# Hybrid layer stack: SSD, product-key experts, gated recurrence, attention and FFNs

A Trainium2 kernel in Tile, and a series of changes to it. Each change is traced through the code, then its result is given.

The kernel runs 256 tokens through a chain of blocks, and its weights stream through `wsp` as 128 x 1024 tiles that `pump_split` divides into a high float32r part and a low remainder. For these tiles TensorE multiplies high by high, high by low and low by high; its results land in PSUM banks of the tags `acc`, `tr` and `sm`, which VectorE and ScalarE evacuate. Each `tick` runs the posts that are due and then steps the generators added by `add_side`, so side work is issued between the weight tiles of the main loop. In the expert block `g_side` produces gate values for four tokens at a time and `u_post` produces activated rows two at a time; both meet in `Hact`, where `ust["J"]` counts rows done and `ust["T"]` counts columns done, and whichever comes second multiplies. Tile tracks the tiles that each instruction reads and writes and supplies the waits between engines.

## The inputs

The reference program's inputs, by name, type and shape:

~~~text
x: float32 [1, 256, 1024]
meta_tokens: float32 [16, 1024]
g_mix: float32 [1, 1024]
w_in: float32 [1, 1024, 5656]
conv_ssd_w: float32 [1, 4, 2560]
conv_ssd_b: float32 [1, 2560]
dt_bias: float32 [1, 24]
a_log: float32 [1, 24]
d_skip: float32 [1, 24]
ssd_norm_w: float32 [1, 1536]
conv_sc_w: float32 [1, 3, 512]
w_out: float32 [1, 2048, 1024]
g_ffn: float32 [1, 1024]
w_q: float32 [1, 1024, 2048]
sub_keys: float32 [1, 8, 2, 128, 128]
expert_u: float32 [1, 16384, 1024]
expert_v: float32 [1, 16384, 1024]
g_final: float32 [1024]
hg_norm_2: float32 [1, 1024]
hg_w_in_2: float32 [1, 1024, 4096]
hg_lb_logits_2: float32 [2, 1024]
hg_out_norm_2: float32 [1, 128]
hg_w_out_2: float32 [1, 1024, 1024]
kv_norm_2: float32 [1024]
w_kv_2: float32 [1024, 256]
attn_norm_2: float32 [1, 1024]
attn_w_q_2: float32 [1, 1024, 1024]
attn_sinks_2: float32 [1, 16]
attn_w_o_2: float32 [1, 1024, 1024]
ffn_norm_2: float32 [2, 1024]
ffn_w_up_2: float32 [2, 1024, 5632]
ffn_conv_w_2: float32 [2, 3, 2816]
ffn_conv_b_2: float32 [2, 2816]
ffn_w_down_2: float32 [2, 2816, 1024]
final_norm_2: float32 [1024]
~~~

## The kernel

This version passes the check below. Parts that the changes do not touch are left out, as marked.

~~~python
import numpy as np
from contextlib import ExitStack
import concourse.bass as bass
import concourse.tile as tile
from concourse import mybir
import concourse._compat as _compat
def _quiet(msg, *args, **kwargs):
    pass
_compat.warn_once_per_call_stack = _quiet
_compat.log.warn_once_per_call_stack = _quiet
try:
    bass.log.warn_once_per_call_stack = _quiet
except Exception:
    pass
F = mybir.dt.float32
FR = mybir.dt.float32r
U32 = mybir.dt.uint32
AF = mybir.ActivationFunctionType
OP = mybir.AluOpType
AX = mybir.AxisListType
EPS = 1e-6
BIG = 1e30
NFF = 22
T0 = 16
_C = {}
def _consts():
    cols, off = [], 0
    def put(name, arr):
        nonlocal off
        arr = np.asarray(arr, np.float32).reshape(128, -1)
        _C[name] = (off, arr.shape[1])
        cols.append(arr)
        off += arr.shape[1]
# ... lines 34 to 52 left out
_P = {}
# ... lines 54 to 59 left out
_R = {"dt_bias": (0, 24), "a_log": (24, 24), "d_skip": (48, 24), "sinks": (72, 16)}
def layout(inp):
    g = {k: np.asarray(v) for k, v in inp.items()}
    def A(w, c0):
        w = w[:, c0:c0 + 128]
        return w.reshape(-1, 128, 128).transpose(1, 0, 2).reshape(128, -1)
    def Bc(w, c0, q):
        return w[q * 256:(q + 1) * 256, c0:c0 + 512].reshape(2, 128, 512).transpose(1, 0, 2).reshape(128, 1024)
# ... lines 68 to 118 left out
    def cols(x):
        return x.reshape(-1, 128).T
    pv = np.zeros((128, _po), np.float32)
    def put(n, arr):
        c0, wd = _P[n]
        pv[:, c0:c0 + wd] = arr.reshape(128, wd)
    put("ssd_norm", cols(g["ssd_norm_w"][0]))
    put("hg_out_norm", cols(g["hg_out_norm_2"][0]))
    def reord(x):
        x = x.reshape(-1, 20, 128)
        return np.concatenate([x[:, 12:16], x[:, 16:20], x[:, :12]], 1).transpose(2, 1, 0)
# ... lines 130 to 146 left out
GAINS = ("g_mix", "g_ffn", "g_final", "hg_norm", "ffn_norm0", "kv_norm", "attn_norm", "ffn_norm1",
         "final_norm")
def build(tc, a, out, dbg=None):
# ... lines 150 to 152 left out
    with top:
        const = top.enter_context(tc.tile_pool(name="const", bufs=1))
        wsp = top.enter_context(tc.tile_pool(name="wsp", bufs=3))
        ps = top.enter_context(tc.tile_pool(name="ps", bufs=2, space=bass.MemoryType.PSUM))
        dram = top.enter_context(tc.tile_pool(name="dram", bufs=1, space=bass.MemoryType.DRAM))
        small = top.enter_context(tc.tile_pool(name="small", bufs=2))
        top.enter_context(tc.manual_schedule())
        V, S, PE, SP = nc.vector, nc.scalar, nc.tensor, nc.sync
        def mm(o, l, r, start, stop_):
            PE.matmul(o, l, r, start=start, stop=stop_)
        def bank(tag):
            return ps.tile([128, 512], F, name=tag, tag=tag, bufs=4 if tag == "acc" else 2)
        def tt(o, x, y, op):
            V.tensor_tensor(out=o, in0=x, in1=y, op=op)
        def ts(o, x, s1, s2, op0, op1=None):
            if op1 is None:
                V.tensor_scalar(o, x, s1, None, op0=op0)
            else:
                V.tensor_scalar(o, x, s1, s2, op0=op0, op1=op1)
        def stt(o, x, s, y, op0, op1):
            V.scalar_tensor_tensor(o, x, s, y, op0=op0, op1=op1)
        def act(o, i, f, **kw):
            S.activation(o, i, f, **kw)
        def bcast_rows(ap, off, n):
            return bass.AP(tensor=ap.tensor, offset=ap.offset + off, ap=[[0, 128], [1, n]])
        def load_gain(pool, name):
            t = pool.tile([128, 1024], F, name="gain_" + name, bufs=1)
            SP.dma_start(t, bcast_rows(a["gains"], GAINS.index(name) * 1024, 1024))
            return t
        def dump(name, t):
            if name in dbg:
                SP.dma_start(dbg[name], t)
        p0 = ExitStack()
        hr = p0.enter_context(tc.tile_pool(name="hr", bufs=1))
        hres = hr.tile([128, 2, 1024], F, name="hres")
        wdh = hr.tile([128, 8, 24], FR, name="wdh")
        wdl = hr.tile([128, 8, 24], FR, name="wdl")
        for b in range(2):
            SP.dma_start(hres[:, b], a["x"][b * 128:(b + 1) * 128])
        xp = ExitStack()
        xpp = xp.enter_context(tc.tile_pool(name="xp", bufs=1))
        gmix = load_gain(xpp, "g_mix")
        cst = const.tile([128, _CST1], F, name="cst")
        SP.dma_start(cst, a["cst"][:, :_CST1])
        metat = xpp.tile([16, 1024], F, name="metat")
        SP.dma_start(metat, a["meta"])
        wdt = xpp.tile([128, 192], F, name="wdt")
        SP.dma_start(wdt, a["w_dt"].rearrange("p k c -> p (k c)"))
        pv = const.tile([128, _po], F, name="pv")
        rows = const.tile([128, 88], F, name="rows")
        def C(n):
            o_, w_ = _C[n]
            return cst[:, o_:o_ + w_] if o_ < _CST1 else cst2[:, o_ - _CST1:o_ - _CST1 + w_]
        def P(n):
            o_, w_ = _P[n]
            return pv[:, o_:o_ + w_]
        def R(n):
            o_, w_ = _R[n]
            return rows[:, o_:o_ + w_]
        ident, tri, ugt, iota = C("ident"), C("tri"), C("ugt"), C("iota")
        ones = const.tile([128, 128], F, name="ones")
        V.memset(ones, 1.0)
        xTh = const.tile([128, 8, 272], FR, name="xTh")
        xTl = const.tile([128, 8, 272], FR, name="xTl")
# ... lines 217 to 224 left out
        RAW, SA, HB = 3, 2, 3
        raws, hs, ls = {}, {}, {}
        def pump_dma():
            while st["dma"] < min(len(srcs), st["split"] + RAW):
                t = wsp.tile([128, 1024], F, name="raw", tag="raw", bufs=RAW)
                SP.dma_start(t, srcs[st["dma"]])
                raws[st["dma"]] = t
                st["dma"] += 1
        def pump_split():
            i = st["split"]
            if i >= len(srcs):
                return
            h = wsp.tile([128, 1024], FR, name="wh", tag="wh", bufs=HB)
            l = wsp.tile([128, 1024], FR, name="wl", tag="wl", bufs=HB)
            r = raws.pop(i)
            act(h, r, AF.Copy)
            tt(l, r, h.bitcast(F), OP.subtract)
            hs[i], ls[i] = h, l
            st["split"] += 1
            pump_dma()
        def pump():
            while st["split"] < min(len(srcs), st["n"] + SA + 1):
                pump_split()
        def wnext():
            pump()
            return take()
        def take():
            n = st["n"]
            st["n"] += 1
            return hs.pop(n), ls.pop(n)
        posts, sides = [], []
        def post(lag, fn):
            posts.append((st["done"] + lag, fn))
        def run_posts(force=False):
            while True:
                due = [p for p in posts if force or p[0] <= st["done"]]
                if not due:
                    return
                for p in due:
                    posts.remove(p)
                    p[1]()
        def add_side(gen, rate=1.0):
            sides.append([gen, rate, 0.0])
        def step_sides():
            for s in list(sides):
                s[2] += s[1]
                while s[2] >= 1.0:
                    s[2] -= 1.0
                    try:
                        next(s[0])
                    except StopIteration:
                        sides.remove(s)
                        break
        def tick():
            st["done"] += 1
            run_posts()
            step_sides()
        def drain():
            run_posts(True)
            while sides:
                step_sides()
                run_posts(True)
        def wait(cond):
            while not cond():
                yield
        def mm_a(o, hl, rh, rl, c0, n):
            h, l = (x.rearrange("p (k c) -> p k c", k=8) for x in hl)
            for k in range(8):
                mm(o, h[:, k], rh[:, k, c0:c0 + n], k == 0, False)
                mm(o, h[:, k], rl[:, k, c0:c0 + n], False, False)
            for k in range(8):
                mm(o, l[:, k], rh[:, k, c0:c0 + n], False, k == 7)
        def wa(o, rh, rl, c0, n):
            mm_a(o, wnext(), rh, rl, c0, n)
            tick()
        def mm_b(o, hl, xh, xl, k0, sl, first, last, nk=2):
            h, l = (x.rearrange("p (k c) -> p k c", k=nk) for x in hl)
            for j in range(nk):
                mm(o, xh[:, k0 + j, sl], h[:, j], first and j == 0, False)
                mm(o, xh[:, k0 + j, sl], l[:, j], False, False)
                mm(o, xl[:, k0 + j, sl], h[:, j], False, last and j == nk - 1)
        def wb(outs, xh, xl, k0, c0, first, last):
            hl = wnext()
            for t in range(2):
                mm_b(outs[t], hl, xh, xl, k0, slice(c0 + t * 128, c0 + t * 128 + 128), first, last)
            tick()
        def rstd_of(ssq, n, width, np_=128):
            v = small.tile([128, 16], F, name="rv")
            r = small.tile([128, 16], F, name="rr")
            v, r = v[:np_, :n], r[:np_, :n]
            ts(v, ssq, 1.0 / width, EPS, OP.mult, OP.add)
            V.reciprocal(v, v)
            act(r, v, AF.Sqrt)
            return r
        def squares(pool, x, ss, np_=128):
            s = pool.tile([128, 1024], F, name="sqs", bufs=1)
            act(s[:np_, :x.shape[-1]], x, AF.Square, accum_out=ss)
        def znorm(pool, x, r, gain, np_=128):
            z = pool.tile([128, 1024], F, name="xz")
            stt(z[:np_], x, r, gain[:np_], OP.mult, OP.mult)
            return z
        def tr_evac(z, h, l, c0, np_=128):
            for q in range(2):
                p = bank("tr").rearrange("p (k t) -> p k t", k=4)[:, :, :np_]
                for k in range(4):
                    PE.transpose(p[:, k], z[:np_, (4 * q + k) * 128:(4 * q + k + 1) * 128], ident[:np_, :np_])
                hh = h[:, 4 * q:4 * q + 4, c0:c0 + np_]
                act(hh, p, AF.Copy)
                tt(l[:, 4 * q:4 * q + 4, c0:c0 + np_], p, hh.bitcast(F), OP.subtract)
        def boundary(pool, res, fin, gain, h, l, head_cols, nh=3):
            fin(0)
            sums = []
            def rs(b, ss):
                if ss.shape[-1] > 1:
                    s1 = small.tile([128, 1], F, name="ss1")
                    tt(s1, ss[:, 0:1], ss[:, 1:2], OP.add)
                    ss = s1
                return rstd_of(ss, 1, 1024)
            r0 = rs(0, fin.ss(0))
            z0 = znorm(pool, res[:, 0], r0[:, 0:1], gain)
            fin.pe(1)
            pump_split()
# ... lines 347 to 349 left out
            tr_evac(z0, h, l, T0)
            z1 = znorm(pool, res[:, 1], r1[:, 0:1], gain)
            pump_split()
            outs = [bank("acc") for _ in range(nh)]
# ... lines 354 to 362 left out
        XC = (T0, T0 + 128, T0 + 256)
        class Fin:
            def __init__(self, pe, fin, ss):
                self.pe, self.fin, self.ss = pe, fin, ss
            def __call__(self, b):
                self.fin(b)
        def out_phase(pool, xh, xl, c0, ks, res):
            ssb = [small.tile([128, 2], F, name=f"ssb{b}") for b in range(2)]
# ... lines 371 to 374 left out
            def half(b, n, p):
                cc = slice(n * 512, n * 512 + 512)
                tt(res[:, b, cc], res[:, b, cc], p, OP.add)
                squares(pool, res[:, b, cc], ssb[b][:, n:n + 1])
            post(1, lambda: [half(b, 0, pp0[b]) for b in range(2)])
            pp1 = [bank("acc") for _ in range(2)]
# ... lines 381 to 384 left out
            def pe(b):
                for i, hl in enumerate(hls):
                    mm_b(pp1[b], hl, xh, xl, 2 * ks[nq - 3 + i], slice(c0 + b * 128, c0 + b * 128 + 128),
                         nq == 3 and i == 0, i == 2)
            pe(0)
            run_posts(True)
# ... lines 391 to 395 left out
        sxa = xp.enter_context(tc.tile_pool(name="sxa", bufs=2))
        ssx = [small.tile([128, 1], F, name=f"ssx{b}") for b in range(3)]
# ... lines 398 to 408 left out
        tr_evac(zm, xTh, xTl, 0, 16)
        act(wdh.rearrange("p k c -> p (k c)"), wdt, AF.Copy)
        tt(wdl.rearrange("p k c -> p (k c)"), wdt, wdh.rearrange("p k c -> p (k c)").bitcast(F), OP.subtract)
        pump()
        xp.close()
        p1 = ExitStack()
        m1 = p1.enter_context(tc.tile_pool(name="m1", bufs=1))
        p1b = ExitStack()
        m2 = p1b.enter_context(tc.tile_pool(name="m2", bufs=2))
        mixh = m1.tile([128, 16, 256], FR, name="mixh")
        mixl = m1.tile([128, 16, 256], FR, name="mixl")
        xbc = m1.tile([128, 20, 272], F, name="xbc")
        zsil = m1.tile([128, 2, 1536], F, name="zsil")
        dt = m1.tile([128, 3, 24], F, name="dt")
        aa = m1.tile([128, 3, 24], F, name="aa")
        ecs = m1.tile([128, 2, 24], F, name="ecs")
        eds = m1.tile([128, 2, 24], F, name="eds")
        etot = m1.tile([128, 24], F, name="etot")
        btok = m1.tile([128, 2, 512], F, name="btok")
        cbm = m1.tile([128, 2, 4, 128], F, name="cbm")
        xw = m1.tile([128, 2, 1536], F, name="xw")
        xdt = m1.tile([128, 2, 1536], F, name="xdt")
        yy = m1.tile([128, 2, 1536], F, name="yy")
# ... lines 432 to 435 left out
        def dt_side():
# ... lines 437 to 445 left out
            u = m1.tile([128, 3, 24], F, name="dtu")
            e = m1.tile([128, 3, 24], F, name="dte")
            zz = m1.tile([128, 3, 24], F, name="dtz")
            z2 = m1.tile([128, 3, 24], F, name="dtz2")
            q = m1.tile([128, 3, 24], F, name="dtq")
            ea = m1.tile([128, 24], F, name="ea")
            act(ea, R("a_log"), AF.Exp)
            tt(u, pdt3, R("dt_bias")[:, None, :].to_broadcast([128, 3, 24]), OP.add)
            ts(q, u, -1.0, None, OP.mult)
            tt(q, q, u, OP.max)
            act(e, q, AF.Exp, scale=-1.0)
            yield
            ts(q, e, 2.0, None, OP.add)
            V.reciprocal(zz.rearrange("p c h -> p (c h)"), q.rearrange("p c h -> p (c h)"))
            tt(zz, zz, e, OP.mult)
            tt(z2, zz, zz, OP.mult)
            ts(q, z2, 2.0 / 19, 2.0 / 17, OP.mult, OP.add)
            yield
            for n in (15, 13, 11, 9, 7, 5, 3, 1):
                tt(q, q, z2, OP.mult)
                ts(q, q, 2.0 / n, None, OP.add)
                if n in (11, 5):
                    yield
            tt(q, q, zz, OP.mult)
            V.memset(dt[:, 0], 0.0)
            stt(dt[:, 1:3], u[:, 1:3], 0.0, q[:, 1:3], OP.max, OP.add)
            stt(dt[:16, 0], u[:16, 0], 0.0, q[:16, 0], OP.max, OP.add)
            stt(aa, dt, -1.0, ea[:, None, :].to_broadcast([128, 3, 24]), OP.mult, OP.mult)
            pd = bank("sm")
            for c in range(2):
# ... lines 476 to 484 left out
        def ssd_group(g):
# ... lines 486 to 488 left out
            iB, iC, iX = g, 4 + g, 8 + 3 * g
            yield from wait(lambda: flag["dt"] and flag["x"] >= 5 * g + 4)
            pA = bank("tr")
            PE.transpose(pA[:16, :128], xbc[:, iB, :16], ident)
# ... lines 493 to 499 left out
            yield
            act(btok[:16, 0, g * 128:(g + 1) * 128], pA[:16, :128], AF.Copy)
            act(btok[:, 1, g * 128:(g + 1) * 128], pA[:, 128:256], AF.Copy)
            tt(hv(xw[:16, 0, cc]), hv(pB[:16, :384]), bc(dt[:, 0, hh], 16), OP.mult)
            tt(cbm[:, :, g], pC[:, :256].rearrange("p (c t) -> p c t", c=2),
               tri[:, None, :].to_broadcast([128, 2, 128]), OP.mult)
            def segm(c):
                r = []
                for hf in range(2):
                    m_ = m2.tile([128, 3, 128], F, name="segm")
                    for j in range(3):
                        h0 = g * 6 + hf * 3 + j
                        act(m_[:, j], ugt, AF.Copy, scale=aa[:, c + 1, h0:h0 + 1])
                    r.append(m_)
                return r
# ... lines 515 to 523 left out
            def segs(ms):
                r = []
                for hf in range(2):
                    p = bank("sm")
                    for j in range(3):
                        mm(p[:, j * 128:(j + 1) * 128], ms[hf][:, j], tri, True, True)
                    r.append(p)
                return r
# ... lines 532 to 534 left out
            def lts(pl):
                r = []
                for p in pl:
                    lt = m2.tile([128, 3, 128], F, name="lt")
                    act(lt, p[:, :384].rearrange("p (h t) -> p h t", h=3), AF.Exp)
                    r.append(lt)
                return r
# ... lines 542 to 546 left out
            def scores(c, lt):
                r = []
                for x in lt:
                    sc = m2.tile([128, 3, 128], F, name="sc", bufs=4)
                    tt(sc, x, cbm[:, c, g][:, None, :].to_broadcast([128, 3, 128]), OP.mult)
                    r.append(sc)
                return r
# ... lines 554 to 560 left out
            pr0 = m2.tile([128, 384], F, name="pr0")
            pr1 = m2.tile([128, 384], F, name="pr1")
            act(pr0, pS0[:, :384], AF.Copy)
            tt(hv(pr1), hv(pS0[:, :384]), bc(etot[:, hh]), OP.mult)
            tt(pr1, pr1, pS1[:, :384], OP.add)
            def ydiag(c, sc):
                p = bank("sm")
                for j in range(6):
                    h_ = g * 6 + j
                    mm(p[:, j * 64:(j + 1) * 64], sc[j // 3][:, j % 3],
                       xdt[:, c, h_ * 64:(h_ + 1) * 64], True, True)
                return p
# ... lines 573 to 579 left out
            for c, py, po in ((0, py0, po0), (1, py1, po1)):
                yt = m2.tile([128, 384], F, name="yt")
                tt(hv(yt), hv(po[:, :384]), bc(ecs[:, c, hh]), OP.mult)
                tt(yt, yt, yy[:, c, cc], OP.add)
                tt(yy[:, c, cc], yt, py[:, :384], OP.add)
                yield
            yield from wait(lambda: flag["z"] >= (384 * g + 383) // 512)
            ssg = small.tile([128, 2], F, name="ssg")
            for c in range(2):
                tt(yy[:, c, cc], yy[:, c, cc], zsil[:, c, cc], OP.mult)
                yt = m2.tile([128, 384], F, name="yt")
# ... lines 591 to 593 left out
            for c in range(2):
                act(yy[:, c, cc], yy[:, c, cc], AF.Copy, scale=r[:, c:c + 1])
            yield
            pF, pG = bank("tr"), bank("tr")
# ... lines 598 to 603 left out
            for j in range(3):
                p = (pF[:, :256], pF[:, 256:], pG[:, :256])[j]
                k = 3 * g + j
                gn = P("ssd_norm")[:, k:k + 1]
                act(mixh[:, k], p, AF.Copy, scale=gn)
                stt(mixl[:, k], p, gn, mixh[:, k].bitcast(F), OP.mult, OP.subtract)
            flag["g"] = g
        cw = P("conv_w").rearrange("p (c w) -> p c w", c=20)
        cb = P("conv_b")
        scwt = P("sc_w").rearrange("p (c w) -> p c w", c=4)
        def xbc_chunk(g, j):
# ... lines 615 to 617 left out
            def fn():
                t = xbc[:, c]
                act(t, pp, AF.Identity, scale=cw[:, c, 3:4], bias=cb[:, c:c + 1])
                for s in (1, 2, 3):
                    stt(t[:, s:], pp[:, :272 - s], cw[:, c, 3 - s:4 - s], t[:, s:], OP.mult, OP.add)
            def fn2():
                act(xbc[:, c], xbc[:, c], AF.Silu)
                flag["x"] = 5 * g + j
# ... lines 626 to 637 left out
                def fn():
                    for b in range(2):
                        act(zsil[:, b, n * 512:(n + 1) * 512], pp[b], AF.Silu)
                    flag["z"] = n
# ... lines 642 to 649 left out
        for i in range(4):
            pc = bank("acc")[:, :272]
            wa(pc, xTh, xTl, 0, 272)
            cs_ = m2.tile([128, 272], F, name="sccs")
            post(1, lambda pc=pc, cs_=cs_: act(cs_, pc, AF.Copy))
            px = bank("acc")[:, :272]
            wa(px, xTh, xTl, 0, 272)
            ac = m2.tile([128, 256], F, name="scac")
            def fn(px=px, cs_=cs_, ac=ac, i=i):
                tt(cs_, px, cs_, OP.mult)
                ts(ac, cs_[:, 16:272], scwt[:, i, 2:3], None, OP.mult)
                stt(ac, cs_[:, 15:271], scwt[:, i, 1:2], ac, OP.mult, OP.add)
                stt(ac, cs_[:, 14:270], scwt[:, i, 0:1], ac, OP.mult, OP.add)
            post(1, fn)
            pb = bank("acc")[:, :256]
            wa(pb, xTh, xTl, T0, 256)
            def fn(pb=pb, ac=ac, i=i):
                tt(ac, pb, ac, OP.mult)
                act(mixh[:, 12 + i], ac, AF.Copy)
            post(1, fn)
            post(2, lambda ac=ac, i=i: tt(mixl[:, 12 + i], ac, mixh[:, 12 + i].bitcast(F), OP.subtract))
# ... lines 671 to 673 left out
        nzp = nz.enter_context(tc.tile_pool(name="nz", bufs=2))
# ... lines 675 to 680 left out
        hsp = dram.tile([128, 2, 1024], F, name="hsp")
# ... lines 682 to 684 left out
        hp = p2.enter_context(tc.tile_pool(name="hp", bufs=1))
        p2a = ExitStack()
        tp = p2a.enter_context(tc.tile_pool(name="tp", bufs=1))
        gp = p2a.enter_context(tc.tile_pool(name="gp", bufs=2))
        Hact = hp.tile([128, 128, 256], F, name="Hact")
        vh = tp.tile([128, 16, 16], F, name="vh")
        ih = tp.tile([128, 16, 16], U32, name="ih")
        ihf = tp.tile([128, 16, 16], F, name="ihf")
        idxT = tp.tile([128, 3, 256], F, name="idxT")
        ust = {"J": 0, "T": 0, "sc": -1, "topk": -1}
        def score(tb, c):
            return Hact[:, 96 + tb * 16 + c, 128:256]
        def q_post(c, pp, qs):
            def f1():
                act(qs[:, 128:384], pp, AF.Copy)
            def f2():
                p = bank("sm")[:, :256].rearrange("p (b k) -> p b k", b=2)
                for b in range(2):
                    mm(p[:, b], qs[:, 128 + b * 128:256 + b * 128], qs[:, :128], True, True)
                def f3():
                    for b in range(2):
                        act(score(b, c), p[:, b], AF.Copy)
                    ust["sc"] = c
                post(1, f3)
            post(1, f1)
            post(2, f2)
        def top16(vals, idxs, src, w, part):
            if part == 0:
                V.max(out=vals[:, 0:8], in_=src)
                V.max_index(out=idxs[:, 0:8], in_max=vals[:, 0:8], in_values=src)
                V.match_replace(out=w, in_to_replace=vals[:, 0:8], in_values=src, imm_value=-3.0e38)
            else:
                V.max(out=vals[:, 8:16], in_=w)
                V.max_index(out=idxs[:, 8:16], in_max=vals[:, 8:16], in_values=w)
        def topk1(tb):
            for c in range(16):
                yield from wait(lambda: ust["sc"] >= c)
                w = gp.tile([128, 512], F, name="cdw", bufs=1)
                for part in range(2):
                    top16(vh[:, c], ih[:, c], score(tb, c), w[:, :128], part)
                yield
            ust["topk"] = tb
        def topk2(tb):
# ... lines 728 to 730 left out
            best = tp.tile([128, 8, 16], F, name="best")
            pos = tp.tile([128, 8, 16], U32, name="pos")
            for h in range(8):
                cdw = gp.tile([128, 512], F, name="cdw", bufs=1)
                cd, w = cdw[:, :256].rearrange("p (a b) -> p a b", a=16), cdw[:, 256:]
                tt(cd, vr[:, h, 0, :, None].to_broadcast([128, 16, 16]),
                   vr[:, h, 1, None, :].to_broadcast([128, 16, 16]), OP.add)
                top16(best[:, h], pos[:, h], cdw[:, :256], w, 0)
                yield
# ... lines 740 to 742 left out
            gt = tp.tile([128, 8, 16], F, name="gt")
            tt(gt, best, best[:, :, 0:1].to_broadcast([128, 8, 16]), OP.subtract)
            act(gt, gt, AF.Exp)
            pu = tp.tile([128, 8, 16], U32, name="pu")
            pf = tp.tile([128, 2, 8, 16], F, name="pf")
# ... lines 748 to 752 left out
            gs_ = tp.tile([128, 8], F, name="gs_")
            V.tensor_reduce(out=gs_, in_=gt, op=OP.add, axis=AX.X)
            V.reciprocal(gs_, gs_)
            tt(gt, gt, gs_[:, :, None].to_broadcast([128, 8, 16]), OP.mult)
            yield
            isel = tp.tile([128, 2, 8, 16], F, name="isel")
            for s in range(2):
                for h2 in range(4):
                    eq = gp.tile([128, 512], F, name="cdw", bufs=1).rearrange("p (h k r) -> p h k r", h=2, k=16)
# ... lines 762 to 764 left out
                    tt(eq, eq, ir[:, hh, s, None, :].to_broadcast([128, 2, 16, 16]), OP.mult)
                    V.tensor_reduce(out=isel[:, s, hh], in_=eq, op=OP.add, axis=AX.X, negate=(s == 0))
                    yield
            pt = bank("tr")
# ... lines 769 to 771 left out
            V.tensor_copy(idxT[:, :, tb * 128:(tb + 1) * 128],
                          pt[:, :384].rearrange("p (j t) -> p j t", j=3))
        def g_side(tb):
            ab, pm = None, None
            for t4 in range(tb * 32, tb * 32 + 34):
                if pm is not None:
                    q4, pg = pm
                    J = ust["J"]
                    tsl = slice(q4 * 4, q4 * 4 + 4)
                    if J > 0:
                        tt(Hact[:, :J, tsl].rearrange("p j t -> p t j"), pg[:, :, :J],
                           Hact[:, :J, tsl].rearrange("p j t -> p t j"), OP.mult)
                    if J < 128:
                        act(Hact[:, J:, tsl].rearrange("p j t -> p t j"), pg[:, :, J:], AF.Copy)
                    ust["T"] = q4 * 4 + 4
                    pm = None
                if ab is not None:
                    q4, A_, B_ = ab
                    pg = bank("sm").rearrange("p (t j) -> p t j", t=4)
                    for j in range(4):
                        mm(pg[:, j], A_[:, j], B_[:, j], True, True)
                    pm = (q4, pg)
                    ab = None
                if t4 < tb * 32 + 32:
                    oA = gp.tile([128, 4, 128], F, name="oA")
                    oB = gp.tile([128, 4, 128], F, name="oB")
                    for j in range(4):
                        t = t4 * 4 + j
                        act(oA[:, j], iota, AF.Square, bias=idxT[:, 0, t:t + 1])
                        ts(oB[:, j], iota, idxT[:, 1, t:t + 1], idxT[:, 2, t:t + 1], OP.is_equal, OP.mult)
                    act(oA, oA, AF.Relu, scale=-1.0, bias=ones[:, 0:1])
                    ab = (t4, oA, oB)
                yield
        def alternate(g1, g2):
            gens = [g1, g2]
            while gens:
                for g in list(gens):
                    try:
                        next(g)
                        yield
                    except StopIteration:
                        gens.remove(g)
        def peer_side():
            yield from topk1(0)
            yield from topk2(0)
            def second():
                yield from topk1(1)
                yield from topk2(1)
            yield from alternate(g_side(0), second())
            yield from g_side(1)
        def sk_load(c):
            qs = gp.tile([128, 512], F, name="oB" if c % 2 else "oA")
            SP.dma_start(qs[:, :128], a["sk"][c])
            return qs
        add_side(peer_side(), 1.1)
        for c in range(16):
            qs = sk_load(c)
            if c < 3:
                q_post(c, heads[c][:, :256], qs)
                if c == 2:
                    run_posts()
            else:
                pp = bank("acc")[:, :256]
                wa(pp, xTh, xTl, T0, 256)
                q_post(c, pp, qs)
        def u_post(j2, pp):
            js = slice(2 * j2, 2 * j2 + 2)
            def f1():
                T = ust["T"]
                if T > 0:
                    act(pp[:, :, :T], pp[:, :, :T], AF.Gelu)
                    post(1, lambda: tt(Hact[:, js, :T], pp[:, :, :T], Hact[:, js, :T], OP.mult))
                if T < 256:
                    act(Hact[:, js, T:], pp[:, :, T:], AF.Gelu)
                ust["J"] = 2 * j2 + 2
            post(1, f1)
# ... lines 848 to 857 left out
        wp = p2.enter_context(tc.tile_pool(name="wp", bufs=2))
        pacc = [bank("acc") for _ in range(4)]
        wts = {}
        def w_split(j2):
            js = slice(2 * j2, 2 * j2 + 2)
            wth = wp.tile([128, 2, 256], FR, name="wth")
            wtl = wp.tile([128, 2, 256], FR, name="wtl")
            act(wth, Hact[:, js], AF.Copy)
            tt(wtl, Hact[:, js], wth.bitcast(F), OP.subtract)
            wts[j2] = (wth, wtl)
        def v_mm(j, hl, t):
            h, l = hl
            wth, wtl = (x[:, j % 2, t * 128:t * 128 + 128] for x in wts[j // 2])
            for n in range(2):
                c_ = slice(n * 512, n * 512 + 512)
                mm(pacc[t * 2 + n], wth, h[:, c_], j == 0, False)
                mm(pacc[t * 2 + n], wth, l[:, c_], False, False)
            for n in range(2):
                c_ = slice(n * 512, n * 512 + 512)
                mm(pacc[t * 2 + n], wtl, h[:, c_], False, j == 127)
        carve = lambda r, n: Hact[:, r:r + n].rearrange("p j t -> p (j t)")
        hold, gfin, ghg, x2 = carve(0, 8), carve(8, 4), carve(12, 4), carve(16, 8)
        class Carve:
            n = 0
            def tile(self, shape, dtype, name=None, bufs=None):
                if name == "sqs":
                    return carve(24, 4)
                self.n += 1
                return carve(28 + 4 * (self.n % 2), 4)
        w_split(0)
        for j in range(125):
# ... lines 889 to 895 left out
            tick()
            if j % 2 == 0 and j // 2 + 1 < 64:
                w_split(j // 2 + 1)
        pump()
# ... lines 900 to 904 left out
        ssv = [small.tile([128, 1], F, name=f"ssv{b}") for b in range(2)]
        ssw = [small.tile([128, 1], F, name=f"ssw{b}") for b in range(2)]
        hold2 = hold.rearrange("p (b d) -> p b d", b=2)
        x22 = x2.rearrange("p (b d) -> p b d", b=2)
        def v_fin(b):
            for n in range(2):
                cc = slice(n * 512, n * 512 + 512)
                tt(hold2[:, b, cc], hold2[:, b, cc], pacc[b * 2 + n], OP.add)
            squares(cv_, hold2[:, b], ssv[b])
            r = rstd_of(ssv[b], 1, 1024)
            stt(x22[:, b], hold2[:, b], r[:, 0:1], gfin, OP.mult, OP.mult)
            squares(cv_, x22[:, b], ssw[b])
        heads = boundary(cv_, x22, Fin(v_tail, v_fin, lambda b: ssw[b]), ghg, xTh, xTl, XC)
        dump("h2", hold2)
        dump("x2", x22)
        x2sp = dram.tile([128, 2, 1024], F, name="x2sp")
# ... lines 921 to 923 left out
        b2 = p3.enter_context(tc.tile_pool(name="b2", bufs=1))
        hres = b2.tile([128, 2, 1024], F, name="hres2")
        cst2 = b2.tile([128, _CST.shape[1] - _CST1], F, name="cst2")
# ... lines 927 to 930 left out
        hg = p4.enter_context(tc.tile_pool(name="hg", bufs=1))
        hg2 = p4.enter_context(tc.tile_pool(name="hg2", bufs=2))
        lbl = P("lb").rearrange("p (r h) -> p r h", r=2)
        lbm = hg.tile([128, 8], F, name="lbm")
        lbe = hg.tile([128, 2, 8], F, name="lbe")
        lb = hg.tile([128, 8], F, name="lbv")
        lb1 = hg.tile([128, 8], F, name="lb1")
        tt(lbm, lbl[:, 0], lbl[:, 1], OP.max)
        tt(lbe, lbl, lbm[:, None, :].to_broadcast([128, 2, 8]), OP.subtract)
        act(lbe, lbe, AF.Exp)
        tt(lbm, lbe[:, 0], lbe[:, 1], OP.add)
        V.reciprocal(lbm, lbm)
        tt(lb, lbe[:, 0], lbm, OP.mult)
        ts(lb1, lb, -1.0, 1.0, OP.mult, OP.add)
        vt = hg.tile([128, 2, 1024], F, name="vt")
        gsil = hg.tile([128, 2, 1024], F, name="gsil")
        oo = hg.tile([128, 2, 1024], F, name="oo")
        oh = hg.tile([128, 8, 256], FR, name="ohh")
        ol = hg.tile([128, 8, 256], FR, name="ohl")
        HQ, HK, HF, HC, HX = {}, {}, {}, {}, {}
        for hb in range(2):
            for d, n in ((HQ, "q"), (HK, "k"), (HF, "f"), (HC, "c")):
                d[hb] = hg.tile([128, 4, 256], F, name=f"h{n}{hb}")
            HX[hb] = hg.tile([128, 4, 128], F, name=f"hx{hb}")
        SC2 = [[hg.tile([128, 4, 128], F, name=f"sc{hb}{b}") for b in range(2)] for hb in range(2)]
        SCALE = 128.0 ** -0.5
        hf = {"q": -1, "v": -1, "g": -1, "o": -1}
        def f_post(h, pp):
            hb, hi = divmod(h, 4)
            def f1():
                act(HF[hb][:, hi], pp, AF.Sigmoid)
            def f2():
                ts(HF[hb][:, hi], HF[hb][:, hi], lb1[:, h:h + 1], lb[:, h:h + 1], OP.mult, OP.add)
            post(1, f1)
            post(2, f2)
        def q_post2(h, pp):
            hb, hi = divmod(h, 4)
            def f1():
                act(HC[hb][:, hi], pp, AF.Silu)
                hf["q"] = h
            post(1, f1)
        def lev_pe(key, qry):
            r = []
            for b in range(2):
                p = bank("sm")
                for i in range(4):
                    mm(p[:, i * 128:(i + 1) * 128], key[:, i, b * 128:(b + 1) * 128],
                       qry[:, i, b * 128:(b + 1) * 128], True, True)
                r.append(p.rearrange("p (h t) -> p h t", h=4))
            return r
        def lev_put(hb, l, pr):
            m_ = lev[:, l][:, None, :].to_broadcast([128, 4, 128])
            for b in range(2):
                if l == 0:
                    tt(SC2[hb][b], pr[b], m_, OP.mult)
                else:
                    V.copy_predicated(SC2[hb][b], m_.bitcast(U32), pr[b])
        def hg_batch(hb):
            yield from wait(lambda: hf["q"] >= 4 * hb + 3)
            ts(HK[hb], HF[hb], -1.0, 1.0, OP.mult, OP.add)
            ts(HC[hb], HC[hb], SCALE, None, OP.mult)
            tt(HQ[hb], HC[hb], HF[hb], OP.mult)
# ... lines 993 to 996 left out
            T = fl(HF[hb])
            for l in range(7):
# ... lines 999 to 1008 left out
                if l < 6:
                    Tn = hg2.tile([128, 512], F, name="hT")[:, :m]
                    tt(Tn, Tv[:, :, 0], Tv[:, :, 1], OP.mult)
                    T = Tn
# ... lines 1013 to 1016 left out
            yield
            act(HX[hb], p.rearrange("p (h t) -> p h t", h=4), AF.Copy)
            yield
        def hg_outs(hb):
# ... lines 1021 to 1032 left out
            ss8 = small.tile([128, 2, 4], F, name="ss8")
            cc = slice(hb * 512, (hb + 1) * 512)
            for b in range(2):
                for i in range(4):
                    sq = hg2.tile([128, 128], F, name="hsq")
# ... lines 1038 to 1046 left out
            for k2 in (2 * hb, 2 * hb + 1):
# ... lines 1048 to 1053 left out
                hh = oh[:, 2 * k2:2 * k2 + 2]
                act(hh, p, AF.Copy, scale=gn)
                stt(ol[:, 2 * k2:2 * k2 + 2], p, gn, hh.bitcast(F), OP.mult, OP.subtract)
        def hg_side():
            yield from hg_batch(0)
            yield from hg_batch(1)
            yield from hg_outs(0)
            yield from hg_outs(1)
        add_side(hg_side())
        for i in range(16):
            if i < 3:
                pp = heads[i][:, :256]
            else:
                pp = bank("acc")[:, :256]
                wa(pp, xTh, xTl, T0, 256)
            (q_post2 if i % 2 else f_post)(i // 2, pp)
            if i == 2:
                run_posts()
        for key, dst, fn in (("v", vt, AF.Copy), ("g", gsil, AF.Silu)):
            for n in range(2):
                pp = [bank("acc") for _ in range(2)]
                for q in range(4):
                    wb(pp, xTh, xTl, 2 * q, T0, q == 0, q == 3)
                def f1(key=key, dst=dst, fn=fn, n=n, pp=pp):
                    for b in range(2):
                        act(dst[:, b, n * 512:(n + 1) * 512], pp[b], fn)
                    hf[key] = n
# ... lines 1081 to 1084 left out
        nzp = nz.enter_context(tc.tile_pool(name="nz3", bufs=2))
# ... lines 1086 to 1091 left out
        def ffn(l, heads, ex):
            f1 = ex.enter_context(tc.tile_pool(name=f"f1{l}", bufs=1))
            f2 = ex.enter_context(tc.tile_pool(name=f"f2{l}", bufs=2))
            fh = f1.tile([128, NFF, 256], FR, name="fh")
            fl_ = f1.tile([128, NFF, 256], FR, name="fl")
            fw = P(f"fw{l}").rearrange("p (c w) -> p c w", w=3)
            fb = P(f"fb{l}")
            def gate_post(i, pg, cv):
                def p1_():
                    act(cv, pg, AF.Copy, scale=fw[:, i, 2:3])
                    for s in (1, 2):
                        stt(cv[:, s:], pg[:, :256 - s], fw[:, i, 2 - s:3 - s], cv[:, s:], OP.mult, OP.add)
                post(1, p1_)
                post(2, lambda: act(cv, cv, AF.Silu, bias=fb[:, i:i + 1]))
            def val_post(i, pv_, cv):
                def p1_():
                    tt(cv, cv, pv_, OP.mult)
                    act(fh[:, i], cv, AF.Copy)
                post(2, p1_)
                post(3, lambda: tt(fl_[:, i], cv, fh[:, i].bitcast(F), OP.subtract))
            for i in range(NFF):
                cv = f2.tile([128, 256], F, name="cv", bufs=4)
# ... lines 1114 to 1125 left out
        kvp = p5.enter_context(tc.tile_pool(name="kvp", bufs=1))
        kvh = kvp.tile([128, 8, 272], FR, name="kvh")
        kvl = kvp.tile([128, 8, 272], FR, name="kvl")
        ex = ExitStack()
        fh, fl_, _ = ffn(0, heads, ex)
        nzp = ex.enter_context(tc.tile_pool(name="nz4", bufs=2))
# ... lines 1132 to 1135 left out
        ssb = [small.tile([128, 1], F, name=f"ssa{b}") for b in range(2)]
# ... lines 1137 to 1144 left out
        at = p5.enter_context(tc.tile_pool(name="at", bufs=1))
        at2 = p5.enter_context(tc.tile_pool(name="at2", bufs=2))
        kT = at.tile([128, 256], F, name="kT")
        vT = at.tile([128, 256], F, name="vT")
        act(kT, heads[0][:, :256], AF.Copy)
        act(vT, heads[1][:, :256], AF.Copy)
        vtok = at.tile([128, 2, 128], F, name="vtok")
        oTh = at.tile([128, 8, 256], FR, name="oTh")
        oTl = at.tile([128, 8, 256], FR, name="oTl")
        af = {"pair": -1}
        def attn_pair(i, qT):
            slope = [2.0 ** (-8.0 * (i + 1) / 16), 2.0 ** (-8.0 * (8 + i + 1) / 16)]
            sc = at2.tile([128, 2, 384], F, name="asc", bufs=3)
# ... lines 1158 to 1169 left out
            mx = at2.tile([128, 2, 2], F, name="amx")
# ... lines 1171 to 1174 left out
            es = at2.tile([128, 2, 2], F, name="aes")
            tt(es, skb, mx, OP.subtract)
            nm = at2.tile([128, 2, 2], F, name="anm")
            ts(nm, mx, -1.0, None, OP.mult)
            act(es, es, AF.Exp)
            dn = at2.tile([128, 2, 2], F, name="adn")
# ... lines 1181 to 1196 left out
            pT = at2.tile([128, 2, 384], F, name="apT")
# ... lines 1198 to 1211 left out
        def attn_side():
            for i in range(8):
                yield from wait(lambda: i in qTs)
                yield from attn_pair(i, qTs.pop(i))
        def v_side():
            p = bank("tr")
            for b in range(2):
                PE.transpose(p[:, b * 128:(b + 1) * 128], vT[:, b * 128:(b + 1) * 128], ident)
            yield
            V.tensor_copy(vtok, p[:, :256].rearrange("p (b c) -> p b c", b=2))
        add_side(v_side())
        add_side(attn_side(), 2.0)
        for i in range(8):
            pq = bank("acc")[:, :256]
            wa(pq, xTh, xTl, T0, 256)
            def f1(i=i, pq=pq):
                qT = at2.tile([128, 256], F, name="aq", bufs=8)
                act(qT, pq, AF.Copy, scale=0.125)
                qTs[i] = qT
# ... lines 1231 to 1233 left out
        nzp = p5.enter_context(tc.tile_pool(name="nz5", bufs=2))
# ... lines 1235 to 1240 left out
        nzp = ex.enter_context(tc.tile_pool(name="nz6", bufs=2))
        gfin = load_gain(nzp, "final_norm")
        fin = out_phase(nzp, fh, fl_, 0, tuple(range(NFF // 2)), hres)
        for b in range(2):
            fin(b)
            s1 = small.tile([128, 1], F, name="ss1")
# ... lines 1247 to 1256 left out
def kernel(**inputs):
# ... lines 1258 to 1262 left out
    for name, x in lay.items():
        arrays[f"in_{name}"] = x
        aps[name] = nc.dram_tensor(f"in_{name}", x.shape, mybir.dt.from_np(x.dtype), kind="ExternalInput").ap()
    out = nc.dram_tensor("out_0_dram", (256, 1024), F, kind="ExternalOutput").ap()
# ... lines 1267 to 1271 left out
~~~

## The check

Each version is built for the chip and then run in the instruction-level simulator with its race detector on. The run must end, and the outputs must be finite and agree with the reference within bounds. A version can fail by a data race (a PSUM bank conflict among them), a semaphore race, a deadlock, NaN or inf, wrong values, a read of memory that it has not written, or a refusal by the build. The simulator fills memory that was never written with NaN and refuses most reads of bytes that still belong to an earlier tile. Tile gives a tile its slot at its first write; tiles of one tag take their slots in the order in which the code first writes them, while other ready work may be reordered; a deadlock over slots is found when the kernel is built.

## Change 1, to the kernel above

~~~diff
--- before.py
+++ after.py
@@ -313,8 +313,12 @@
             r = small.tile([128, 16], F, name="rr")
             v, r = v[:np_, :n], r[:np_, :n]
             ts(v, ssq, 1.0 / width, EPS, OP.mult, OP.add)
-            V.reciprocal(v, v)
-            act(r, v, AF.Sqrt)
+            t = small.tile([128, 16], F, name="rt")[:np_, :n]
+            V.reciprocal(t, v)
+            act(r, t, AF.Sqrt)
+            stt(t, r, -0.5, r, OP.mult, OP.mult)
+            tt(t, t, v, OP.mult)
+            stt(r, t, 1.5, r, OP.add, OP.mult)
             return r
         def squares(pool, x, ss, np_=128):
             s = pool.tile([128, 1024], F, name="sqs", bufs=1)
@@ -781,10 +785,11 @@
                     if J > 0:
                         tt(Hact[:, :J, tsl].rearrange("p j t -> p t j"), pg[:, :, :J],
                            Hact[:, :J, tsl].rearrange("p j t -> p t j"), OP.mult)
-                    if J < 128:
-                        act(Hact[:, J:, tsl].rearrange("p j t -> p t j"), pg[:, :, J:], AF.Copy)
                     ust["T"] = q4 * 4 + 4
+                    late = (pg, J, tsl)
                     pm = None
+                else:
+                    late = None
                 if ab is not None:
                     q4, A_, B_ = ab
                     pg = bank("sm").rearrange("p (t j) -> p t j", t=4)
@@ -801,6 +806,9 @@
                         ts(oB[:, j], iota, idxT[:, 1, t:t + 1], idxT[:, 2, t:t + 1], OP.is_equal, OP.mult)
                     act(oA, oA, AF.Relu, scale=-1.0, bias=ones[:, 0:1])
                     ab = (t4, oA, oB)
+                if late is not None and late[1] < 128:
+                    pg, J, tsl = late
+                    act(Hact[:, J:, tsl].rearrange("p j t -> p t j"), pg[:, :, J:], AF.Copy)
                 yield
         def alternate(g1, g2):
             gens = [g1, g2]
~~~

The change adds one Newton refinement after the square root in `rstd_of`, using a new tile `rt`, and moves the copy into `Hact[:, J:, tsl]` in `g_side` to the end of the step. Two things are to be checked: whether the old `pg` keeps its `sm` bank until the deferred copy has read it, and whether `v` still holds mean square plus `EPS` when the refinement reads it.

`late = (pg, J, tsl)` is built while `pg` still names the bank from `pm`; only later does `pg = bank("sm")` rebind the name. `pg, J, tsl = late` restores bank, row count and columns before the copy. The tag `sm` has 2 slots and a step allocates one `sm` bank; `q_post`, the other printed user of `sm` in this block, has made its last bank before `topk1(0)` ends, because `topk1` waits for `ust["sc"]` to reach 15. So the new bank takes the other slot, whose earlier readers were all issued before this step. The old bank's slot can be claimed only by a first write that follows the copy in the code. The copy waits on nothing issued after it, so no circle over the slots forms. No `yield` stands between `ust["T"] = q4 * 4 + 4` and the copy, so no `f1` comes between them.

`ts` writes mean square plus `EPS` into `v`, and `V.reciprocal(t, v)` writes `t`. Nothing rewrites `v` before `tt(t, t, v, OP.mult)` reads it. The lines leave `t` as -0.5·r·r·v and then `r` as r·(1.5 + t), the Newton step for an inverse square root. Apart from rounding, it sharpens `r`.

Verdict: it passes the check.

Result: the version passed the check.

## Change 2, to the kernel above

~~~diff
--- before.py
+++ after.py
@@ -781,10 +781,11 @@
                     if J > 0:
                         tt(Hact[:, :J, tsl].rearrange("p j t -> p t j"), pg[:, :, :J],
                            Hact[:, :J, tsl].rearrange("p j t -> p t j"), OP.mult)
-                    if J < 128:
-                        act(Hact[:, J:, tsl].rearrange("p j t -> p t j"), pg[:, :, J:], AF.Copy)
                     ust["T"] = q4 * 4 + 4
+                    late = (pg, J, tsl)
                     pm = None
+                else:
+                    late = None
                 if ab is not None:
                     q4, A_, B_ = ab
                     pg = bank("sm").rearrange("p (t j) -> p t j", t=4)
~~~

The change takes the copy of `pg[:, :, J:]` into `Hact[:, J:, tsl]` out of `g_side` and records its arguments in `late` instead. Two things are to be checked: whether every element of `Hact[:, js, :T]` holds its gate value when `u_post` multiplies by it, and whether `ust["T"]` advances only over columns whose values from `pg` have been used for all rows.

In `f1`, `act(Hact[:, js, T:], pp[:, :, T:], AF.Gelu)` writes columns from `T` up. In `g_side` the remaining `tt` writes rows below `J`, and `score` touches only columns 128 to 255. `late` is assigned and never read. `ust["J"]` becomes `2 * j2 + 2` only at the end of `f1`, so every earlier step of `g_side` saw a `J` of at most `2 * j2` and skipped the rows `js`. Those rows have no writer in the first columns below `T`.

The first `ust["T"] = q4 * 4 + 4` stands behind 16 printed yields in `topk1`, 17 in `topk2`, 2 in `g_side` and the 2 that `alternate` gives to `second()`, at 1.1 steps a tick, and the waits in `topk1` end with the posts of the last `q_post`; 128 rows need 128 weight tiles, one tick each. So `J` is below 128 there. `T` becomes 4 although `pg[:, :, J:]` has no reader.

The next `f1` finds `T > 0` and posts `tt(Hact[:, js, :T], pp[:, :, :T], Hact[:, js, :T], OP.mult)`. It reads `Hact` bytes that were never written and still belong to an earlier tile, and the simulator refuses the read. A chip would multiply by leftovers.

Verdict: it reads memory that it has not written, or goes out of bounds.

Result: the version read memory that it had not written, or went out of bounds.

~~~text
RuntimeError: Attempt to read data for sbuf tensor Hact_2777 (id: 352) accessed memory that's potentially conflicting with
  - mixl_208 (line 419, 
~~~

## Change 3, on top of change 1

~~~diff
--- before.py
+++ after.py
@@ -785,11 +785,10 @@
                     if J > 0:
                         tt(Hact[:, :J, tsl].rearrange("p j t -> p t j"), pg[:, :, :J],
                            Hact[:, :J, tsl].rearrange("p j t -> p t j"), OP.mult)
+                    if J < 128:
+                        act(Hact[:, J:, tsl].rearrange("p j t -> p t j"), pg[:, :, J:], AF.Copy)
                     ust["T"] = q4 * 4 + 4
-                    late = (pg, J, tsl)
                     pm = None
-                else:
-                    late = None
                 if ab is not None:
                     q4, A_, B_ = ab
                     pg = bank("sm").rearrange("p (t j) -> p t j", t=4)
@@ -806,9 +805,6 @@
                         ts(oB[:, j], iota, idxT[:, 1, t:t + 1], idxT[:, 2, t:t + 1], OP.is_equal, OP.mult)
                     act(oA, oA, AF.Relu, scale=-1.0, bias=ones[:, 0:1])
                     ab = (t4, oA, oB)
-                if late is not None and late[1] < 128:
-                    pg, J, tsl = late
-                    act(Hact[:, J:, tsl].rearrange("p j t -> p t j"), pg[:, :, J:], AF.Copy)
                 yield
         def alternate(g1, g2):
             gens = [g1, g2]
~~~

The change moves the copy of `pg[:, :, J:]` into `Hact` from the end of the `g_side` step to directly after the multiply, and drops `late`. Two things are to be checked: whether the copy reads the bank in `pm` before `pg` is bound to a new one, and whether `Hact[:, J:, tsl]` is written before `u_post` acts on the advanced `ust["T"]`.

`q4, pg = pm` binds the bank that the step before filled with `mm(pg[:, j], A_[:, j], B_[:, j], True, True)` for `j` from 0 to 3, that is 4 x 128 fp32 values, the whole 2 KiB. The multiply reads `pg[:, :, :J]` and the copy `pg[:, :, J:]`; both stand above `pg = bank("sm")`. All 512 columns are read, from the right bank, by instructions that stand in the code before the first write of the next `sm` tile. All uses of `late` go together, so no name dangles.

The copy is issued, then `ust["T"]` is raised, and control leaves the generator only at `yield`. An `f1` that sees the new `T` is therefore issued after the copy, and Tile makes the `tt` over `Hact[:, js, :T]` wait for ScalarE's write to the overlapping bytes. Every column below `T` was handled with `J` at most `2 * j2`, so the rows `js` lie in `J:` of each such copy. Rows below `J` received their activation from `f1` earlier and take the gate in the multiply. Each element gets both factors.

Verdict: it passes the check.

Result: the version passed the check.

## Change 4, on top of change 1

~~~diff
--- before.py
+++ after.py
@@ -806,9 +806,6 @@
                         ts(oB[:, j], iota, idxT[:, 1, t:t + 1], idxT[:, 2, t:t + 1], OP.is_equal, OP.mult)
                     act(oA, oA, AF.Relu, scale=-1.0, bias=ones[:, 0:1])
                     ab = (t4, oA, oB)
-                if late is not None and late[1] < 128:
-                    pg, J, tsl = late
-                    act(Hact[:, J:, tsl].rearrange("p j t -> p t j"), pg[:, :, J:], AF.Copy)
                 yield
         def alternate(g1, g2):
             gens = [g1, g2]
~~~

The change deletes the end-of-step copy of `pg[:, :, J:]` into `Hact[:, J:, tsl]` from `g_side`, while `late` is still assigned. Two things are to be checked: whether the rows of `Hact` from `J` up receive their gate values before `u_post` reads `Hact[:, js, :T]`, and whether each `sm` bank bound to `pg` has had all its needed columns read before its slot is reused.

For rows from `J` up, the deleted `act` was the line that carried gate values into columns below `T`. The `tt` kept in `g_side` is bounded by `Hact[:, :J, tsl]`, and the `act` on `Hact` in `f1` fills `Hact[:, js, T:]`. Row pairs arrive in order and `ust["J"]` grows by 2 per `f1`, so when `f1` handles `js` no earlier step of `g_side` had a `J` above `2 * j2`. Columns 0 to 3 of those rows have been written by nothing.

The tuple `late` is a Python reference and issues no instruction, so `pg[:, :, J:]` has no reader. After the `tt` the bank has no pending use, and the products written into a later `sm` bank overwrite the unread gates in one of 2 slots, while `ust["T"]` already counts their columns.

The first such step follows 16 printed yields in `topk1`, whose waits end with the posts of the last `q_post`, 17 in `topk2`, 2 in `g_side` and the 2 that `alternate` gives to `second()`, at 1.1 per tick, against 128 weight tiles for 128 rows, so rows remain. The next `f1` sees `T > 0`, and its posted `tt` takes `Hact[:, js, :T]` as an input. Those bytes still belong to an earlier tile; the read is refused, and a chip would multiply by stale data.

Verdict: it reads memory that it has not written, or goes out of bounds.

Result: the version read memory that it had not written, or went out of bounds.

~~~text
RuntimeError: Attempt to read data for sbuf tensor Hact_2813 (id: 361) accessed memory that's potentially conflicting with
  - mixl_220 (line 423, 
~~~
